# A change to a kernel

A Trainium2 kernel in Tile. Each change is traced through the code before it is run; then its result is given, and at the end why.

## The inputs

From the reference program:

~~~python
D_MODEL = 1024
BATCH = 1
SEQ = 512
DEPTH = 1
MEM_LEN = 256
HEAD_DIM = 64
CONV_CH = D_MODEL // 4
ATTN_HEADS = (3 * D_MODEL // 4) // HEAD_DIM
ATTN_WIDTH = ATTN_HEADS * HEAD_DIM
MIX_WIDTH = CONV_CH + ATTN_WIDTH
IN_WIDTH = 2 * CONV_CH + 3 * ATTN_WIDTH
CONV_KERNEL = 31
DILATED_BRANCHES = ((128, 1), (512, 4), (2048, 16))
ROPE_THETA = 10000.0
MEM_HEADS = 4
MEM_HEAD_DIM = D_MODEL // MEM_HEADS
N_GROUPS = 4
EXPERTS_PER_GROUP = 8
N_EXPERTS = N_GROUPS * EXPERTS_PER_GROUP
TOP_K = 2
EXPERT_FF = D_MODEL // 2
DISPATCH_BLOCK = 256
NORM_EPS = 1e-6
LN_EPS = 1e-5
kernel_name = 'hybrid_conv_dilated_attn_hmoe_encoder'
_drawn_inputs = setup_inputs
def setup_inputs(seed: int = 0) -> dict:
    key = jax.random.key(seed)
    ks = jax.random.split(key, 26)
    f32 = jnp.float32
    D = D_MODEL
    def nrm(k, shape, scale):
        return jax.random.normal(k, shape, f32) * scale
    def gain(k, shape):
        return 1.0 + 0.02 * jax.random.normal(k, shape, f32)
    return {
        'x': jax.random.normal(ks[0], (BATCH, SEQ, D), f32),
        'mem': jax.random.normal(ks[1], (BATCH, MEM_LEN, D), f32),
        'positions': jnp.arange(SEQ, dtype=jnp.int32),
        'mix_norm_g': gain(ks[2], (DEPTH, D)),
        'w_in': nrm(ks[3], (DEPTH, D, IN_WIDTH), D ** -0.5),
        'conv_dw_w': nrm(ks[4], (DEPTH, CONV_KERNEL, CONV_CH), CONV_KERNEL ** -0.5),
        'conv_dw_b': nrm(ks[5], (DEPTH, CONV_CH), 0.02),
        'conv_ln_g': gain(ks[6], (DEPTH, CONV_CH)),
        'conv_ln_b': nrm(ks[7], (DEPTH, CONV_CH), 0.02),
        'conv_out_g': gain(ks[8], (DEPTH, CONV_CH)),
        'attn_out_g': gain(ks[9], (DEPTH, ATTN_WIDTH)),
        'w_out': nrm(ks[10], (DEPTH, MIX_WIDTH, D), MIX_WIDTH ** -0.5),
        'xattn_norm_g': gain(ks[11], (DEPTH, D)),
        'mem_norm_g': gain(ks[12], (DEPTH, D)),
        'w_xq': nrm(ks[13], (DEPTH, D, D), D ** -0.5),
        'w_xk': nrm(ks[14], (DEPTH, D, D), D ** -0.5),
        'w_xv': nrm(ks[15], (DEPTH, D, D), D ** -0.5),
        'w_xo': nrm(ks[16], (DEPTH, D, D), D ** -0.5),
        'moe_norm_g': gain(ks[17], (DEPTH, D)),
        'w_group': nrm(ks[18], (DEPTH, D, N_GROUPS), D ** -0.5),
        'b_group': nrm(ks[19], (DEPTH, N_GROUPS), 0.01),
        'w_router': nrm(ks[20], (DEPTH, D, N_EXPERTS), D ** -0.5),
        'b_router': nrm(ks[21], (DEPTH, N_EXPERTS), 0.01),
        'w1': nrm(ks[22], (DEPTH, N_EXPERTS, D, EXPERT_FF), D ** -0.5),
        'w3': nrm(ks[23], (DEPTH, N_EXPERTS, D, EXPERT_FF), D ** -0.5),
        'w2': nrm(ks[24], (DEPTH, N_EXPERTS, EXPERT_FF, D), EXPERT_FF ** -0.5),
        'final_norm_g': gain(ks[25], (D,)),
    }
def setup_inputs(seed=0):
    import zlib
    import numpy as np
    out = dict(_drawn_inputs(seed))
    spreads = {}
    factors = {'conv_ln_g': 3.106,
     'conv_ln_b': 4.205,
     'conv_out_g': 3.412,
     'attn_out_g': 2.676,
     'xattn_norm_g': 8.0,
     'mem_norm_g': 7.333,
     'b_group': 28.408,
     'b_router': 46.112,
     'final_norm_g': 7.909,
     'moe_norm_g': 8.0}
    for name, (base, spread) in spreads.items():
        noise = np.random.default_rng([zlib.crc32(name.encode()), seed]).standard_normal(out[name].shape)
        drawn = base * np.exp(spread * noise) if base else spread * noise
        out[name] = __import__('jax').numpy.asarray(drawn.astype(out[name].dtype))
    for name, factor in factors.items():
        out[name] = (out[name] * factor).astype(out[name].dtype)
    return out
~~~

## The kernel

This version passes the check below. Parts that the changes do not touch are left out, as marked.

~~~python
from contextlib import ExitStack, contextmanager, nullcontext
import numpy as np
import concourse.bass as bass
import concourse.tile as tile
from concourse import mybir
F32 = mybir.dt.float32
F32R = mybir.dt.float32r
I32 = mybir.dt.int32
BF = mybir.dt.bfloat16
AF = mybir.ActivationFunctionType
ALU = mybir.AluOpType
AX = mybir.AxisListType
PSUM = bass.MemoryType.PSUM
S = 512
D = 1024
NT = S // 128
DC = D // 128
# ... lines 18 to 23 left out
NE = 32
NG = 4
FF = 512
CAP = 64
# ... lines 28 to 30 left out
V_XA, V_MEM, V_MOE, V_DW, V_DB, V_LG, V_LB, V_CO, V_AO, V_FN, V_MIX, V_N = 0, 8, 16, 24, 86, 88, 90, 92, 94, 100, 108, 116
# ... lines 32 to 48 left out
    for _ in range(5):
# ... lines 50 to 54 left out
def rows(ap, n):
    return bass.AP(tensor=ap.tensor, offset=ap.offset, ap=[[0, 128], [1, n]])
def rows2(ap):
    return bass.AP(tensor=ap.tensor, offset=ap.offset, ap=[[2, 128], [256, 4], [1, 2]])
def swapped(c):
    return c & 4 | (c & 1) << 1 | c >> 1 & 1
class K:
# ... lines 62 to 67 left out
        if self.dbg is not None and name in self.dbg:
            self.nc.sync.dma_start(self.dbg[name], ap)
    def ps(self, tag, shape=(128, 512), dt=F32):
        return self.psum.tile(list(shape), dt, tag=tag, name=f"ps_{tag}", bufs=self.PSB[tag])
    def copy(self, out, in_):
        self.flip ^= 1
        if self.flip:
            self.nc.scalar.activation(out, in_, AF.Copy)
        else:
            self.nc.vector.tensor_copy(out, in_)
# ... lines 78 to 93 left out
    def queued(self):
# ... lines 95 to 97 left out
        last = {}
        E = mybir.EngineType
        for i in traced[n:]:
            if i.engine in (E.PE, E.Activation, E.DVE, E.Pool) and not isinstance(i, mybir.InstDMACopy):
                if i.engine in last:
                    self.tc.add_manual_dep(i, last[i.engine].name, mybir.DependencyInfo(
                        mybir.DependencyClass.NoSync, mybir.DependencyReason.DATA), reason="queued")
                last[i.engine] = i
    def mm(self, *args, **kw):
        ins = self.nc.tensor.matmul(*args, **kw)
        return self.tc.keep_in_program_order(ins) if self.ordered else ins
# ... lines 109 to 111 left out
    def mm3(self, out, lhs, rhs, first, last):
        mm = self.mm
        (lh, ll), (rh, rl) = lhs, rhs
        mm(out, lh, rh, start=first, stop=False)
        mm(out, lh, rl, start=False, stop=False)
        mm(out, ll, rh, start=False, stop=last)
# ... lines 118 to 128 left out
            hi = pool.tile([128, 4, 256], F32R, name="whi", tag="whi")
            lo = pool.tile([128, 4, 256], F32R, name="wlo", tag="wlo")
# ... lines 131 to 151 left out
    def setup(self, ctx):
        nc, tc, a = self.nc, self.tc, self.a
        self.PSB = {"pj": 2, "tr": 2, "s": 2, "o": 1, "m": 1}
        self.psum = ctx.enter_context(tc.tile_pool(name="psum", bufs=1, space=PSUM))
        cp = self.cp = ctx.enter_context(tc.tile_pool(name="consts", bufs=1))
# ... lines 157 to 162 left out
        self.inv, self.ident, self.slot = early[:, 0:32], early[:, 32:160], early[:, C_SLOT - C_INV:C_W - C_INV]
        self.ones = cp.tile([128, 128], F32, name="ones")
        self.mhalf = cp.tile([128, 8], F32, name="mhalf")
        self.VT = cp.tile([128, V_N], F32, name="vt")
# ... lines 167 to 215 left out
    def begin(self):
# ... lines 217 to 232 left out
        self.hT = (hi, lo)
# ... lines 234 to 239 left out
        def turned(ps, t):
            for c in (0, 4, 1, 5, 2, 6, 3, 7):
                i = (c // 4) * 2 + t % 2
                nc.tensor.transpose(ps[c % 4][:, i * 128:i * 128 + 128], xs[:, t, c * 128:c * 128 + 128], self.ident)
        def part(ps, g, c):
            p = ps[c % 4][:, (c // 4) * 256:(c // 4) * 256 + 256]
            sl = slice(g * 256, g * 256 + 256)
            self.split(p, hi[:, c, sl], lo[:, c, sl], scale=self.VT[:, V_MIX + c:V_MIX + c + 1])
        def products(g, out, k, which):
            for i in range(2):
                (lh, ll), (rh, rl) = self.tok(self.hT, k, 2 * g + i), w(k)
# ... lines 251 to 255 left out
        with self.queued():
            p = self.ps("pj")
            for i in range(WARM):
                nc.tensor.matmul(p, warm, warm[:].unsqueeze(1).to_broadcast([128, 4, 128]), start=True, stop=True)
            ps = [self.ps(tag) for tag in ("tr", "s", "tr", "s")]
            out = [self.ps("pj") for _ in range(2)]
# ... lines 262 to 274 left out
            ps = [self.ps(tag) for tag in ("o", "m", "tr", "s")]
            out += [self.ps(tag) for tag in ("tr", "s")]
# ... lines 277 to 304 left out
    def tok(self, T, k, t):
        sl = slice(t * 128, t * 128 + 128)
        hi, lo = T
        return hi[:, k, sl], (lo[k // 4][:, k % 4, sl] if isinstance(lo, list) else lo[:, k, sl])
    def conv_products(self):
# ... lines 310 to 316 left out
        for t in range(NT):
            dg = self.at.tile([128, 128], F32, name="dg", tag="ru")
            nc.vector.tensor_scalar(dg, self.ident, self.rs0[:, t:t + 1], 0.5, op0=ALU.mult, op1=ALU.mult)
            nc.tensor.matmul(p[:, t * 128:t * 128 + 128], self.ones, dg, start=True, stop=True)
# ... lines 321 to 323 left out
        for m in range(2):
            p = self.ps("pj")
            for k in range(DC):
                self.mm3(p, wg(k, m * 128, m * 128 + 128), (self.hT[0][:, k, :], self.hT[1][:, k, :]), k == 0, k == DC - 1)
# ... lines 328 to 331 left out
        for m in range(2):
            p = self.ps("pj")
            for k in range(DC):
                self.mm3(p, wa(k, m * 128, m * 128 + 128), (self.hT[0][:, k, :], self.hT[1][:, k, :]), k == 0, k == DC - 1)
            nc.vector.tensor_tensor(self.cpad[:, m, 15:15 + S], p, sg[:, m, :], op=ALU.mult)
    def conv_depthwise(self):
        nc = self.nc
        self.cacc = self.cv.tile([128, 2, S], F32, name="sg")
        w = lambda k, m: self.VT[:, V_DW + 2 * k + m:V_DW + 2 * k + m + 1]
        b = lambda m: self.VT[:, V_DB + m:V_DB + m + 1]
# ... lines 342 to 361 left out
    def conv_finish(self):
# ... lines 363 to 365 left out
        for t in range(NT):
            p = self.ps("m")
            for m in range(2):
                nc.tensor.transpose(p[:, m * 128:m * 128 + 128], self.cacc[:, m, t * 128:t * 128 + 128], self.ident)
# ... lines 370 to 378 left out
        for m in range(2):
            p = self.ps("m")
            for t in range(NT):
                nc.tensor.transpose(p[:, t * 128:t * 128 + 128], z[t][:, m * 128:m * 128 + 128], self.ident)
            nc.vector.tensor_scalar(zz2[:, m, :], p, self.VT[:, V_LG + m:V_LG + m + 1], self.VT[:, V_LB + m:V_LB + m + 1],
                                    op0=ALU.mult, op1=ALU.add)
        for m in range(2):
# ... lines 386 to 388 left out
            self.split(zz2[:, m, :], hi[:, m, :], lo[:, m, :], scale=self.VT[:, V_CO + m:V_CO + m + 1])
# ... lines 390 to 400 left out
    def project_pair(self, j):
        w = self.pair_weights(j)
        out = []
        for t in range(NT):
            p = self.ps("pj")
            for k in range(DC):
                self.mm3(p[:, 0:256], self.tok(self.hT, k, t), w(k), k == 0, k == DC - 1)
            out.append(self.rotated(p, t))
        return out
    def rotated(self, p, t):
# ... lines 411 to 414 left out
        cos = self.cs[:, t, :].unsqueeze(1).to_broadcast([128, 8, 32])
        sin = self.sn[:, t, :].unsqueeze(1).to_broadcast([128, 8, 32])
# ... lines 417 to 423 left out
    def project_v(self, g, w=None):
        w = w or self.v_weights(g)
        out = []
        for t in range(NT):
            p = self.ps("pj")
            for k in range(DC):
                self.mm3(p[:, 0:256], self.tok(self.hT, k, t), w(k), k == 0, k == DC - 1)
            v = self.at.tile([128, 256], F32, name="v", bufs=8)
            self.nc.scalar.activation(v, p[:, 0:256], AF.Copy, scale=self.rs0[:, t:t + 1])
            out.append(v)
        return out
    def pair_operands(self, qr):
        nc = self.nc
        own = (slice(0, 64), slice(64, 128))
# ... lines 438 to 440 left out
        for src, hi in ((0, qs), (2, ks)):
            p = self.ps("tr")
            for t in range(NT):
                nc.tensor.transpose(p[:, t * 128:t * 128 + 128], qr[t][:, src:src + 2, :].rearrange("p x f -> p (x f)"),
                                    self.ident)
            for i in range(2):
                a, b = own[i], own[1 - i]
                nc.scalar.activation(hi[i][a, :], p[a, :], AF.Copy)
                if src == 0:
                    nc.vector.tensor_tensor(hi[i][b, :], p[a, :], hi[i][a, :].bitcast(F32), op=ALU.subtract)
                else:
                    nc.scalar.activation(hi[i][b, :], p[a, :], AF.Copy)
                    nc.vector.tensor_tensor(kl[i][a, :], p[a, :], hi[i][a, :].bitcast(F32), op=ALU.subtract)
        return [(qs[i], ks[i], kl[i]) for i in range(2)]
    def low_keys(self):
# ... lines 456 to 458 left out
        for i in range(2):
            b = slice(64 - 64 * i, 128 - 64 * i)
# ... lines 461 to 483 left out
    def head_transposed(self, ws):
        pt = []
        for t in range(NT):
            p2 = self.ps("tr")
            for kt in range(NT):
                self.nc.tensor.transpose(p2[:, kt * 128:kt * 128 + 128], ws[t][:, kt * 128:kt * 128 + 128], self.ident)
            if t % 2 == 0:
                pt.append(self.at.tile([128, NT, 256], F32, name="pt", bufs=4))
            self.copy(pt[-1][:, :, (t % 2) * 128:(t % 2) * 128 + 128], p2.rearrange("p (a b) -> p a b", a=NT))
        return pt
    def attend_out(self, j, pts, v):
# ... lines 495 to 503 left out
        self.split(o, self.aT[0][:, 2 + j, :], self.aT[1][:, 2 + j, :], scale=self.VT[:, V_AO + j:V_AO + j + 1])
# ... lines 505 to 513 left out
    def column_sums(self, src, name):
        p = self.ps("m")
        for t in range(NT):
            self.nc.tensor.matmul(p[:, t:t + 1], src[:, t * 128:t * 128 + 128], self.ones[:, 0:1], start=True, stop=True)
# ... lines 518 to 520 left out
    def mem_transposed(self):
        nc = self.nc
        m = [self.wst.tile([128, D], F32, name="mem", tag="wst") for _ in range(2)]
# ... lines 524 to 530 left out
        self.rsqrt(rs, ss, 1.0 / D, 1e-6)
        for t in range(2):
            nc.scalar.activation(m[t], m[t], AF.Copy, scale=rs[:, t:t + 1])
        for c in range(DC):
            p = self.ps("m")
            for t in range(2):
                nc.tensor.transpose(p[:, t * 128:t * 128 + 128], m[t][:, c * 128:c * 128 + 128], self.ident)
            self.split(p[:, 0:ML], T[:, 0, c, :], T[:, 1, c, :], scale=self.VT[:, V_MEM + c:V_MEM + c + 1])
        self.memT = T
    def mem_keys(self):
        T = self.memT
        self.KT = self.act.tile([128, 2, DC, ML], F32R, name="KmT", tag="act")
        for u in range(4):
            w = self.wunit([(self.a["w_xk"][0], u * 256, 256)])
            for m in range(2):
                p = self.ps("pj")
# ... lines 547 to 549 left out
    def mem_values(self, u):
        T = self.memT
        if u == 0:
            self.Vm = self.act.tile([128, 2, 2, D], F32R, name="Vm", tag="act")
        w = self.wunit([(self.a["w_xv"][0], u * 256, 256)])
        for t in range(2):
            p = self.ps("pj")
# ... lines 557 to 560 left out
    def mix_unit(self, u, w, t, at={}):
        nc = self.nc
        p = self.ps(("pj", "s")[t % 2])
# ... lines 564 to 569 left out
    def cross_unit(self, u, w, t, at={}):
        p = self.ps(("pj", "s")[t % 2])
# ... lines 572 to 577 left out
    def residual(self, name, unit, tiles, pool, before=None):
# ... lines 579 to 587 left out
        tiles(lambda u, t, at={}: unit(u, w[u - 2], t, at), drop)
    def half_transposed(self, t, b, tag, between=None):
        p = self.ps(tag)
        for c in range(4):
            if c == 2 and between:
                between()
# ... lines 594 to 599 left out
    def mix_out(self, pool):
# ... lines 601 to 603 left out
        lo = [self.xk.tile([128, 4, S], F32R, name="h2T_lo", tag="x8", bufs=4) for _ in range(2)]
        ss = self.sf.tile([128, NT, 2], F32, name="ss2", bufs=1)
        def half_done(t, b):
            p = self.half_transposed(t, b, "tr")
            sl = slice(t * 128, t * 128 + 128)
            self.split(p, hi[:, b * 4:b * 4 + 4, sl], lo[b][:, :, sl])
# ... lines 610 to 623 left out
        self.rsqrt(self.rs2, self.rs2, 1.0 / D, 1e-6)
# ... lines 625 to 628 left out
    def cross_queries(self, h):
# ... lines 630 to 633 left out
        ps = [self.ps(tag) for tag in (("o", "m") if h == 0 else ("pj", "pj"))]
        n = 2 if h == 0 else 1
        for i in range(n):
            sl = slice(i * S // n, (i + 1) * S // n)
            for m in range(2):
                for k in range(DC):
                    self.mm3(ps[m][:, sl], w(k, m * 128, m * 128 + 128),
                             (self.h2T[0][:, k, sl], self.h2T[1][k // 4][:, k % 4, sl]), k == 0, k == DC - 1)
# ... lines 642 to 644 left out
    def cross_softmax(self, h):
        nc = self.nc
        pw = []
        for t in range(NT):
            p = self.ps("s")
            for c in range(2):
                cc = 2 * h + c
                q, sl = self.qT[h // 2], slice(t * 128, t * 128 + 128)
                qq = (q[:, 0, cc % 4, sl], q[:, 1, cc % 4, sl])
# ... lines 654 to 666 left out
    def cross_turned(self, pw):
        nc = self.nc
        pts = []
        for kt in range(2):
            p = self.ps("tr")
            for t in range(NT):
                nc.tensor.transpose(p[:, t * 128:t * 128 + 128], pw[t][:, kt * 128:kt * 128 + 128], self.ident)
# ... lines 674 to 678 left out
    def cross_values(self, h, pts):
        if h == 0:
            self.oT = [self.xk.tile([128, 2, DC, 128], F32R, name="oT", tag="x8", bufs=4) for _ in range(NT)]
# ... lines 682 to 690 left out
    def cross_out(self, loads):
# ... lines 692 to 696 left out
        self.G = self.xm.tile([128, NT, NE], F32, name="G")
        self.M = self.xm.tile([128, NT, NE], BF, name="M")
        self.RK = self.xm.tile([128, NT, NE], F32, name="RK")
        lgs = self.rt.tile([128, NT, 36], F32, name="lg", bufs=1)
        hTs, logits, ranks = {}, {}, {}
        def turned(t, b, between=None):
            p = self.half_transposed(t, b, "tr", between)
            hTs[t, b] = hT = self.rh.tile([128, 4, 128], F32, name="hmT")
            copied = nc.scalar.activation(hT, p, AF.Copy)
            with self.behind(copied):
                self.half_squares(self.rw, t, b, ss)
        def routed(t, b):
            hT = hTs.pop((t, b))
            if b == 0:
                logits[t] = self.ps(("m", "o")[t % 2])
            for k in range(4):
                self.mm(logits[t][:, 0:36], hT[:, k, :], self.wr[:, b * 4 + k, :], start=b == 0 and k == 0,
                        stop=b == 1 and k == 3)
            if b == 1:
                self.oT[t] = None
                self.hm.append(self.xk.tile([128, 2, D], F32R, name="hm", tag="x8", bufs=4))
                ranks[t] = self.route_tile(t, logits.pop(t), ss, rs, lgs)
        def tiles(unit, drop):
            do = lambda f, *args: (lambda: f(*args))
            rank = lambda t: ranks[t]()
            with self.in_order():
# ... lines 723 to 736 left out
                add, self.gathered = self.first_gather()
# ... lines 738 to 750 left out
    def route_tile(self, t, p, ss, rs, lgs):
# ... lines 752 to 757 left out
        self.rsqrt(r, r, 1.0 / D, 1e-6)
        lg = lgs[:, t, :]
        V.scalar_tensor_tensor(lg, p[:, 0:36], r, self.br, op0=ALU.mult, op1=ALU.add)
        rev = self.C[:, C_REV - C_LT:C_REV - C_LT + NE]
        gl, el = lg[:, 0:NG], lg[:, NG:NG + NE]
        def keys(v, m, n, name):
            k, key = one(name + "k"), row(name + "key", n)
            V.scalar_tensor_tensor(key, v, m, rev[:, 0:n], op0=ALU.is_equal, op1=ALU.mult)
# ... lines 766 to 774 left out
        em = row("em", NE)
        by_group = lambda v: v.rearrange("p (g e) -> p g e", g=NG)
        masked(by_group(em), by_group(el), pen[:].unsqueeze(2).to_broadcast([128, NG, NE // NG]), m1)
        key1, k1 = keys(em, m1, NE, "a")
        no1 = row("no1", NE)
        V.tensor_scalar(no1, key1, k1, -2.0 * BIG, op0=ALU.is_equal, op1=ALU.mult)
        masked(em, em, no1, m2)
        key2, k2 = keys(em, m2, NE, "b")
        oh2 = row("oh2", NE)
        V.tensor_scalar(oh2, key2, k2, None, op0=ALU.is_equal)
        M = self.M[:, t, :]
        V.scalar_tensor_tensor(M, no1, 0.0, oh2, op0=ALU.is_lt, op1=ALU.add)
        with self.tc.high_priority(offset=-60 if t < NT - 1 else 0):
            h = self.xacc[:, t, :]
            for b in range(2):
                c = slice(b * 512, b * 512 + 512)
# ... lines 791 to 795 left out
                else:
                    hn = self.rh.tile([128, 512], F32, name="hn", tag="hmT")
                    nc.scalar.activation(parts(hn[:]), turned, AF.Copy, scale=r)
# ... lines 799 to 813 left out
        def rank():
            p = self.ps(("m", "o")[t % 2])
            for t0 in range(t):
                self.mm(p[:, 0:NE], self.onesb, self.M[:, t0, :], start=t0 == 0, stop=False)
            self.mm(p[:, 0:NE], self.LTb, M, start=t == 0, stop=True)
            V.scalar_tensor_tensor(self.RK[:, t, :], p[:, 0:NE], 1.0, M, op0=ALU.add, op1=ALU.mult)
        return rank
    def counts(self):
        nc = self.nc
        p = self.ps("o")
        for t in range(NT):
            nc.tensor.matmul(p[:, 0:NE], self.onesb, self.M[:, t, :], start=t == 0, stop=t == NT - 1)
        cm = self.xm.tile([128, 1], F32, name="cm")
        nc.vector.tensor_reduce(cm, p[:, 0:NE], AX.X, ALU.max)
# ... lines 828 to 831 left out
    def load(self, count=1):
        for _ in range(count):
            n = self.loaded
            while n in FIRST:
                n += 1
            if n >= len(PIECES):
                return
            self.loaded = n + 1
            left = len(PIECES) - n
            if left > 4:
                self.fetch(n, self.region(n))
            elif left == 1:
                for j in range(2):
                    for k in range(4):
                        c0 = 512 + j * 256
                        w = self.a["w2"][0, NE - 2:NE, k * 128:k * 128 + 128, c0:c0 + 256]
                        self.nc.sync.dma_start(self.last_piece(j, k), w.rearrange("e p f -> p e f"))
    def fetch(self, n, to):
        pr, kind, k, e = PIECES[n]
        if e is None:
            w = self.a["w2"][0, 2 * pr:2 * pr + 2, k * 128:k * 128 + 128, 0:512].rearrange("e p f -> p e f")
            self.nc.sync.dma_start(to, w)
            return
        w = self.a[("w1", "w3", "w2")[kind]][0, 2 * pr + e]
        if kind < 2:
# ... lines 857 to 860 left out
    def load_first(self, i):
        n = FIRST[i]
        self.first[n] = to = self.wsp.tile([128, 2, 512], F32, name="first", tag=("whi", "wlo")[i > 1])
        self.fetch(n, to[:])
    def region(self, n):
        return self.ring[(n - sum(f < n for f in FIRST)) % len(self.ring)]
    def piece(self, *which):
        n = PIECES.index(which)
        return self.first.pop(n)[:] if n in FIRST else self.region(n)
    def last_piece(self, j, k):
        r = self.region(len(PIECES) - 4 + 2 * j + k // 2)
        return r[:, k % 2, :].rearrange("p (e f) -> p e f", e=2)
    def hot(self, oh, d, t):
        self.nc.vector.tensor_tensor(oh[:, t, :].rearrange("p (e s) -> p e s", s=CAP),
                                     self.iota[:].unsqueeze(1).to_broadcast([128, 4, CAP]),
                                     self.RK[:, t, 4 * d:4 * d + 4].unsqueeze(2).to_broadcast([128, 4, CAP]), op=ALU.is_equal)
    def take(self, p, oh, cc, t, start, stop):
        for i in range(2):
            self.mm(p[:, cc % 2 * 256:cc % 2 * 256 + 256], self.hm[t][:, i, cc * 128:cc * 128 + 128], oh[:, t, :],
                    start=start and i == 0, stop=stop and i == 1)
    def put(self, xT, p, cc):
        g = self.gmo[:, swapped(cc):swapped(cc) + 1]
        src = p[:, cc % 2 * 256:cc % 2 * 256 + 256]
        if cc // 2 % 2:
            self.nc.scalar.activation(xT[cc // 4][:, cc % 4, :], src, AF.Copy, scale=g)
        else:
            self.nc.vector.tensor_scalar(xT[cc // 4][:, cc % 4, :], src, g, None, op0=ALU.mult)
    def slots(self):
        return (self.mr.tile([128, NT, 4 * CAP], F32R, name="onehot", bufs=1),
                lambda: [self.wsp.tile([128, 4, 4 * CAP], F32, name="xT", tag="whi") for _ in range(2)])
    def first_gather(self):
        oh, xT = self.slots()
        ps = [self.ps(tag) for tag in ("tr", "s", "s", "tr")]
        def add(t, chunks=range(DC)):
            if chunks[0] == 0:
                self.hot(oh, 0, t)
            for cc in chunks:
                self.take(ps[cc // 2], oh, cc, t, t == 0 and cc % 2 == 0, t == NT - 1 and cc % 2 == 1)
        def end():
            x = xT()
            put = lambda chunks: [self.put(x, ps[cc // 2], cc) for cc in chunks]
            def rest():
                add(NT - 1, range(DC // 2, DC))
                put(range(DC // 2, DC))
# ... lines 905 to 912 stand in the diff
                    self.take(p, oh, cc, t, t == 0, t == NT - 1)
            for cc in (2 * b, 2 * b + 1):
                self.put(xT, p, cc)
    def by_expert(self):
        nc = self.nc
        p = self.ps("m")
        for t in range(NT):
            self.turn(p[0:NE, t * 128:t * 128 + 128], self.RK[:, t, :])
        self.RT = self.mx.tile([128, S], BF, name="rkT")
        nc.gpsimd.memset(self.RT, 0.0)
        nc.vector.tensor_copy(self.RT[0:NE, :], p[0:NE, :])
        self.idb = self.mx.tile([128, NE], BF, name="idb")
        nc.vector.tensor_copy(self.idb, self.ident[:, 0:NE])
        self.Ghl = self.mx.tile([128, NT, NE // 4, 2, 4], F32R, name="ghl")
        for t in range(NT):
# ... lines 928 to 934 stand in the diff
                self.mm(p[:, 0:8], oh[:, t, j * 128:j * 128 + 128], self.Ghl[:, t, d].rearrange("p i e -> p (i e)"),
                        start=t == 0, stop=t == NT - 1)
            for i in range(2):
                q, e = slice(i * 64, i * 64 + 64), 2 * j + i
# ... lines 939 to 988 stand in the diff
                for i in range(2):
                    self.mm(ps[h][i * 64:i * 64 + 64, :], hT[:, k, i * 64:i * 64 + 64], w[i][:, h, :],
                            start=k == 0, stop=k == 3)
            self.load(2)
        out = []
        for h in range(2):
            ys = self.wsp.tile([128, 2, 512], F32R, name="ys", tag="wlo")
            self.gated(ys, ps[h], gt, 512)
            out.append(ys)
        return out
    def gated(self, ys, p, gt, n, before=None):
        nc = self.nc
        nc.scalar.activation(ys[:, 0, 0:n], p[:, 0:n], AF.Copy, scale=gt)
        if before:
            before()
        nc.vector.scalar_tensor_tensor(ys[:, 1, 0:n], p[:, 0:n], gt, ys[:, 0, 0:n].bitcast(F32), op0=ALU.mult,
                                       op1=ALU.subtract)
    def outputs(self, w, hT, gt, n, ys, before=None):
        p = self.ps("s")
        for k in range(4):
            for i in range(2):
                self.mm(p[i * 64:i * 64 + 64, 0:n], hT[:, k, i * 64:i * 64 + 64], w(i, k),
# ... lines 1011 to 1016 stand in the diff
            then(t)
    def scatter_tile(self, t, parts, c0, n, tags):
        ops = [(ct, ys[:, i, 0:n]) for ct, ys in parts for i in range(2)]
        p = self.ps(tags[t % len(tags)])
        for j, (ct, y) in enumerate(ops):
# ... lines 1022 to 1065 stand in the diff
            w = ((lambda e, k: self.piece(pr, 2, k, None)[:, e, :]) if j == 0 else
                 (lambda e, k: self.last_piece(j - 1, k)[:, e, :]))
            ys = self.outputs(w, hT, gt, c1 - c0, y2[j % 2], before)
            return [(ct, ys)], c0, c1 - c0, ("o", "m", "tr", "tr")
        steps = {0: [(0, 0)], 1: [(1, 0)], 2: [(0, 1), (2, 0), (1, 1)],
# ... lines 1071 to 1076 stand in the diff
        with self.queued():
            last = out(2, lambda: self.scatter_tile(0, *todo))
            for t in range(1, NT):
                self.scatter_tile(t, *todo)
            self.finish_part(0, 0, 512, [NT - 1])
            self.finish_part(1, 512, 768, range(NT))
# ... lines 1083 to 1100 stand in the diff
        nc = self.nc
        for t in tiles:
            x = self.xacc[:, t, c0:c1]
            nc.scalar.activation(self.fj[:, 0:c1 - c0], x, AF.Square, scale=1.0 / 32.0,
                                 accum_out=self.fss[:, t, j:j + 1])
            if j == 0:
                nc.gpsimd.tensor_tensor(self.fo[t][:, 0:512], x, self.fg[:, 0:512], op=ALU.mult)
    def finish_step(self, step, t):
        nc = self.nc
        x, r, s2 = self.xacc[:, t, 768:D], self.frs[:, t:t + 1], self.fss[:, t, 2:3]
        if step == 0:
            nc.vector.tensor_tensor_reduce(self.fk[:, 0:256], x, x, 1.0 / D, 1e-6, ALU.mult, ALU.add, s2)
        elif step == 1:
            nc.vector.tensor_scalar(r, s2, self.fss[:, t, 0:1], self.fss[:, t, 1:2], op0=ALU.add, op1=ALU.add)
            nc.gpsimd.tensor_tensor(r, r, self.mhalf[:, 0:1], op=ALU.pow)
        else:
            fo = self.fo[t]
            nc.scalar.activation(fo[:, 0:512], fo[:, 0:512], AF.Copy, scale=r)
            nc.vector.scalar_tensor_tensor(fo[:, 512:D], self.xacc[:, t, 512:D], r, self.fg[:, 512:D],
                                           op0=ALU.mult, op1=ALU.mult)
            nc.sync.dma_start(self.a["out"][0, t * 128:t * 128 + 128, :], fo)
    def overflow(self, pool):
        nc, tc, a = self.nc, self.tc, self.a
        go = pool.tile([128, NT, NE], F32, name="go")
        hT = self.act.tile([128, DC, S], F32, name="ohT", tag="act")
        for t in range(NT):
            nc.vector.scalar_tensor_tensor(go[:, t, :], self.RK[:, t, :], CAP + 0.5, self.G[:, t, :],
                                           op0=ALU.is_ge, op1=ALU.mult)
            h = pool.tile([128, D], F32, name="oh")
            nc.vector.tensor_tensor(h, self.hm[t][:, 0, :].bitcast(F32), self.hm[t][:, 1, :].bitcast(F32), op=ALU.add)
            for b in range(2):
                p = self.ps("tr")
                for c in range(4):
                    cc = b * 4 + c
                    nc.tensor.transpose(p[:, c * 128:c * 128 + 128], h[:, cc * 128:cc * 128 + 128], self.ident)
                for c in range(4):
                    cc = swapped(b * 4 + c)
                    nc.vector.tensor_scalar(hT[:, cc, t * 128:t * 128 + 128], p[:, c * 128:c * 128 + 128],
                                            self.gmo[:, cc:cc + 1], None, op0=ALU.mult)
        with tc.For_i(0, NE, 1) as e:
            w1 = self.act.tile([128, DC, FF], F32, name="ow1", tag="act")
            w3 = self.act.tile([128, DC, FF], F32, name="ow3", tag="act")
            w2 = pool.tile([128, FF // 128, D], F32, name="ow2")
# ... lines 1144 to 1152 left out
            for f in range(FF // 128):
                ps = []
                for w, tag in ((w1, "pj"), (w3, "s")):
                    p = self.ps(tag)
                    for k in range(DC):
                        nc.tensor.matmul(p, w[:, k, f * 128:f * 128 + 128], hT[:, k, :], start=k == 0, stop=k == DC - 1)
                    ps.append(p)
                nc.scalar.activation(sT[:, f, :], ps[0], AF.Silu)
                nc.vector.tensor_tensor(sT[:, f, :], sT[:, f, :], ps[1], op=ALU.mult)
            for t in range(NT):
                for nh in range(2):
                    p = self.ps("pj")
# ... lines 1165 to 1169 left out
    def finish(self, pool):
        nc = self.nc
        fg = pool.tile([128, D], F32, name="ofg")
        nc.sync.dma_start(fg, rows(self.a["final_norm_g"], D))
        for t in range(NT):
            o = pool.tile([128, D], F32, name="fo", bufs=1)
            ss = self.sm.tile([128, 1], F32, name="nss", bufs=2)
            rs = self.sm.tile([128, 1], F32, name="nrs", bufs=2)
            nc.scalar.activation(o, self.xacc[:, t, :], AF.Square, accum_out=ss)
            self.rsqrt(rs, ss, 1.0 / D, 1e-6)
            nc.vector.scalar_tensor_tensor(o, self.xacc[:, t, :], rs, fg, op0=ALU.mult, op1=ALU.mult)
            nc.sync.dma_start(self.a["out"][0, t * 128:t * 128 + 128, :], o)
    def run(self, ctx):
        nc, tc, a = self.nc, self.tc, self.a
        self.sm = ctx.enter_context(tc.tile_pool(name="small", bufs=2))
# ... lines 1185 to 1187 left out
        self.wsp = sctx.enter_context(tc.tile_pool(name="wsp", bufs=4))
# ... lines 1189 to 1191 left out
        with tc.tile_pool(name="conv", bufs=1, side="right") as self.cv, \
                tc.tile_pool(name="att", bufs=2, side="right") as self.at:
# ... lines 1194 to 1196 left out
            nc.gpsimd.memset(self.ones, 1.0)
# ... lines 1198 to 1242 left out
        self.xacc = xm.tile([128, NT, D], F32, name="xacc")
        with tc.tile_pool(name="w2", bufs=2, side="right") as w2:
            self.mix_out(w2)
        self.qT = {}
        with tc.tile_pool(name="xp", bufs=2, side="right") as self.xp:
# ... lines 1248 to 1263 left out
        region = lambda pool, n, tag=None: pool.tile([128, n, 2, 512], F32, name="ring", tag=tag or "ring")
# ... lines 1265 to 1268 left out
        self.rh = rctx.enter_context(tc.tile_pool(name="rows", bufs=2, side="right"))
# ... lines 1270 to 1273 left out
        nc.sync.dma_start(self.wr[:, :, NG:NG + NE], a["w_router"][0].rearrange("(k p) e -> p k e", p=128))
        nc.sync.dma_start(self.br[:, 0:NG], rows(a["b_group"], NG))
        nc.sync.dma_start(self.br[:, NG:NG + NE], rows(a["b_router"], NE))
        nc.gpsimd.tensor_tensor(self.wr, self.wr, self.VT[:, V_MOE:V_MOE + 8].unsqueeze(2).to_broadcast([128, DC, 36]),
                                op=ALU.mult)
        self.C = rt.tile([128, C_INV - C_LT], F32, name="cst", bufs=1)
        nc.sync.dma_start(self.C, a["const"][:, C_LT:C_INV])
        self.iota = xm.tile([128, CAP], F32, name="iota")
        nc.sync.dma_start(self.iota, a["const"][:, C_IOTA:C_IOTA + CAP])
        self.onesb = xm.tile([128, 128], BF, name="onesb")
        nc.gpsimd.memset(self.onesb, 1.0)
        self.LTb = rt.tile([128, 128], BF, name="ltb", bufs=1)
        nc.gpsimd.tensor_copy(self.LTb, self.C[:, 0:128])
        self.ring, self.loaded, self.first, self.halves = [], 0, {}, {}
        for pool, n, tag in ((r1, RING1, None),) + ((self.act, 4, "act"),) * 5:
            self.add_regions(region(pool, n, tag))
        for i in range(len(self.ring)):
            self.load()
        def loads(i):
            if i == 0:
                for _ in range(3):
                    self.add_regions(region(self.wst, 1, "wst"))
                    self.load()
            else:
                for k in ((0, 1, 2, 3), (4, 5))[i - 1]:
                    self.load_first(k)
        self.cross_out(loads)
        rctx.close()
        wctx.close()
        self.mx = mctx.enter_context(tc.tile_pool(name="mx", bufs=1))
        for i in range(RING2):
# ... lines 1305 to 1316 stand in the diff
        sctx.close()
        with tc.If(count > CAP):
            with tc.tile_pool(name="over", bufs=1) as pool:
                self.overflow(pool)
                self.finish(pool)
# ... lines 1322 to 1333 stand in the diff
NAMES = ["x", "mem", "positions", "mix_norm_g", "w_in", "conv_dw_w", "conv_dw_b", "conv_ln_g", "conv_ln_b",
         "conv_out_g", "attn_out_g", "w_out", "xattn_norm_g", "mem_norm_g", "w_xq", "w_xk", "w_xv", "w_xo",
         "moe_norm_g", "w_group", "b_group", "w_router", "b_router", "w1", "w3", "w2", "final_norm_g"]
def build(tc, a, dbg=None):
    with ExitStack() as ctx:
        k = K(tc, a, dbg)
        k.setup(ctx)
        k.run(ctx)
        k.dump("VT", k.VT[:])
        k.dump("cs", k.cs[:])
        k.dump("sn", k.sn[:])
HAS_OUT = True
def kernel(**inputs):
    import concourse.bacc as bacc
    from concourse.bass_utils import run_bass_kernel_spmd
    nc = bacc.Bacc("TRN2", target_bir_lowering=False, num_devices=1)
    arrays, a = {}, {}
    for name in NAMES + ["const"]:
        v = constants() if name == "const" else np.ascontiguousarray(inputs[name])
        arrays[f"in_{name}_dram"] = v
        a[name] = nc.dram_tensor(f"in_{name}_dram", v.shape, mybir.dt.from_np(v.dtype), kind="ExternalInput").ap()
    a["out"] = nc.dram_tensor("out_0_dram", (1, S, D), F32, kind="ExternalOutput").ap()
    with tile.TileContext(nc, schedule_with_timeline_sim=True) as tc:
        build(tc, a)
    r = run_bass_kernel_spmd(nc, [arrays], core_ids=[0])
    return r.results[0]["out_0_dram"]
~~~

## The check

Each version is built for the chip and then run in the instruction-level simulator with its race detector on. The run must end, and the outputs must be finite and agree with the reference within bounds. A version can fail by a data race, a semaphore race, a deadlock, NaN or inf, wrong values, a read of memory that it has not written, or a refusal by the build. The simulator fills memory that was never written with NaN and refuses most reads of bytes that still belong to an earlier tile. Tile gives a tile its slot at its first write; tiles of one tag take their slots in the order in which the code first writes them, while other ready work may be reordered; a deadlock over slots is found when the kernel is built.

## Change 1, to the kernel above

~~~diff
--- before.py
+++ after.py
@@ -905,8 +905,8 @@
             put(range(DC // 2))
             return oh, x, rest
         return add, end
-    def gather4(self, d, oh, xT):
-        for b, tag in enumerate(("s", "s", "pj", "pj")):
+    def gather4(self, d, oh, xT, tags):
+        for b, tag in tags:
             p = self.ps(tag)
             for cc in (2 * b, 2 * b + 1):
                 for t in range(NT):
@@ -928,7 +928,7 @@
             G = self.G[:, t, :].rearrange("p (d e) -> p d e", e=4)
             self.split(G, self.Ghl[:, t, :, 0, :], self.Ghl[:, t, :, 1, :])
     def slot_gates(self, d, oh):
-        gt = self.sm.tile([128, 2], F32, name="gt", bufs=2)
+        gt = self.sm.tile([128, 2], F32, name="gt", bufs=3)
         for j in range(2):
             p = self.ps(("o", "m")[j])
             for t in range(NT):
@@ -939,50 +939,55 @@
                 self.nc.scalar.activation(gt[q, j:j + 1], p[q, e:e + 1], AF.Copy)
                 self.nc.vector.tensor_tensor(gt[q, j:j + 1], gt[q, j:j + 1], p[q, 4 + e:5 + e], op=ALU.add)
         return gt
-    def one_hots(self, pr, ct):
+    def ranks_spread(self, pr):
+        p = self.ps("tr")
         for i in range(2):
+            e = 2 * pr + i
+            self.mm(p[i * 64:i * 64 + 64, :], self.idb[:, e:e + 1].to_broadcast([128, 64]), self.RT, start=True, stop=True)
+        return p
+    def one_hots(self, d, tag):
+        ct = self.wsp.tile([128, 2, 512], F32R, name="ct", tag=tag)
+        ps = [self.ranks_spread(2 * d + j) for j in range(2)]
+        for j in range(2):
+            self.nc.vector.tensor_scalar(ct[:, j, :], ps[j], self.slot, None, op0=ALU.is_equal)
+        return ct
+    def experts_up(self, pr, xT, tag, rest=None):
+        nc = self.nc
+        j, s0 = pr % 2, pr % 2 * 128
+        hs = [self.ps(tag) for _ in range(2)]
+        for k2 in range(DC // 2):
+            if rest is not None and k2 == 1:
+                rest()
+            for kind in range(2):
+                w = [self.piece(pr, kind, k2, e) for e in range(2)]
+                for k in (2 * k2, 2 * k2 + 1):
+                    for i in range(2):
+                        self.mm(hs[kind][i * 64:i * 64 + 64, :],
+                                xT[k // 4][:, swapped(k) % 4, s0 + i * 64:s0 + i * 64 + 64], w[i][:, k % 2, :],
+                                start=k == 0, stop=k == DC - 1)
+                self.load(sum(PIECES.index((pr, kind, k2, e)) not in FIRST for e in range(2)))
+                del w
+        if j == 0:
+            self.sl = self.wsp.tile([128, 2, 512], F32, name="sl", tag="whi")
+        sl = self.sl[:, j, :]
+        nc.scalar.activation(sl, hs[0], AF.Silu)
+        nc.vector.tensor_tensor(sl, sl, hs[1], op=ALU.mult)
+    def hidden_turned(self, pairs):
+        for pr in pairs:
+            j, d = pr % 2, pr // 2
+            if j == 0:
+                self.eT[d % 2] = self.wsp.tile([128, 2, 512], F32, name="eT", tag=("whi", "wlo")[d % 2])
             p = self.ps("tr")
-            e = 2 * pr + i
-            self.mm(p, self.idb[:, e:e + 1].to_broadcast([128, 128]), self.RT, start=True, stop=True)
-            q = slice(i * 64, i * 64 + 64)
-            self.nc.vector.tensor_scalar(ct[q, :], p[q, :], self.slot[q, :], None, op0=ALU.is_equal)
-    def experts_up(self, d, xT, rest=None):
-        nc = self.nc
-        for j in range(2):
-            pr, s0 = 2 * d + j, j * 128
-            hs = [self.ps(("pj", "s")[j]) for _ in range(2)]
-            for k2 in range(DC // 2):
-                if rest is not None and j == 0 and k2 == 1:
-                    rest()
-                for kind in range(2):
-                    w = [self.piece(pr, kind, k2, e) for e in range(2)]
-                    for k in (2 * k2, 2 * k2 + 1):
-                        for i in range(2):
-                            self.mm(hs[kind][i * 64:i * 64 + 64, :],
-                                    xT[k // 4][:, swapped(k) % 4, s0 + i * 64:s0 + i * 64 + 64], w[i][:, k % 2, :],
-                                    start=k == 0, stop=k == DC - 1)
-                    self.load(sum(PIECES.index((pr, kind, k2, e)) not in FIRST for e in range(2)))
-                    del w
-            if j == 0:
-                self.sl = self.wsp.tile([128, 2, 512], F32, name="sl", tag="whi")
-            sl = self.sl[:, j, :]
-            nc.scalar.activation(sl, hs[0], AF.Silu)
-            nc.vector.tensor_tensor(sl, sl, hs[1], op=ALU.mult)
-    def hidden_turned(self):
-        if self.eT is None:
-            self.eT = self.wsp.tile([128, 2, 512], F32, name="eT", tag="whi")
-        for j in range(2):
-            p = self.ps("pj")
             for c in range(4):
                 self.turn(p[:, c * 128:c * 128 + 128], self.sl[:, j, c * 128:c * 128 + 128])
-            self.copy(self.eT[:, j, :], p)
-        self.sl = None
-    def hidden(self, j):
-        return self.eT[:, j, :].rearrange("p (a b) -> p a b", a=4)
+            self.copy(self.eT[d % 2][:, j, :], p)
+            if j == 1:
+                self.sl = None
+    def hidden(self, pr):
+        return self.eT[pr // 2 % 2][:, pr % 2, :].rearrange("p (a b) -> p a b", a=4)
     def experts_down(self, pr, gt):
-        j = pr % 2
-        hT = self.hidden(j)
-        ps = [self.ps(tag) for tag in (("tr", "tr"), ("o", "m"))[j]]
+        hT = self.hidden(pr)
+        ps = [self.ps(tag) for tag in ("o", "m")]
         for k in range(4):
             w = [self.piece(pr, 2, k, e) for e in range(2)]
             for h in range(2):
@@ -1011,6 +1016,9 @@
                         start=k == 0, stop=k == 3)
         self.gated(ys, p, gt, n, before)
         return ys
+    def scatter_pair(self, ct, ys, tags):
+        for i in range(2 * NT):
+            self.scatter_tile(i % NT, [(ct, ys[i // NT])], i // NT * 512, 512, tags[i:i + 1])
     def scatter(self, parts, c0, n, tags, then=lambda t: None):
         for t in range(NT):
             self.scatter_tile(t, parts, c0, n, tags)
@@ -1022,44 +1030,59 @@
             self.mm(p[:, 0:n], ct[:, t * 128:t * 128 + 128], y, start=j == 0, stop=j == len(ops) - 1)
         xs = self.xacc[:, t, c0:c0 + n]
         self.nc.vector.tensor_tensor(xs, xs, p[:, 0:n], op=ALU.add)
-    def experts(self, oh, xT, rest):
-        self.sl = self.eT = None
+    def experts(self, gathered):
+        self.sl, self.eT = None, [None, None]
+        oh, xT, rest = gathered
+        gathered.clear()
+        near, far = ("s", "s", "pj", "pj", "tr", "tr", "s", "s"), ("s", "s", "tr", "tr", "o", "m", "s", "s")
+        end = ("pj", "pj", "tr", "tr", "o", "m", "pj", "pj")
         with self.in_order():
-            gt, ys = None, []
-            for d in range(NE // 4):
-                self.experts_up(d, xT, rest if d == 0 else None)
-                last = d == NE // 4 - 1
+            gt = None
+            for d in range(NE // 4 - 1):
+                self.experts_up(2 * d, xT, "pj", rest)
+                rest = None
+                self.experts_up(2 * d + 1, xT, "s")
                 if d == 0:
                     now = self.slot_gates(0, oh)
+                for t in range(NT):
+                    self.hot(oh, d + 1, t)
                 if d:
-                    ys = [self.experts_down(2 * d - 2 + j, gt[:, j:j + 1]) for j in range(2)]
-                gt = now
-                self.hidden_turned()
-                if not last:
-                    for t in range(NT):
-                        self.hot(oh, d + 1, t)
-                    self.gather4(d + 1, oh, xT)
+                    ct = self.one_hots(d - 1, "wlo")
+                    ys = self.experts_down(2 * d - 2, gt[:, 0:1])
+                self.gather4(d + 1, oh, xT, ((0, "pj"), (1, "pj")))
+                self.hidden_turned((2 * d, 2 * d + 1))
+                nxt = self.slot_gates(d + 1, oh)
                 if d:
-                    ct = self.wsp.tile([128, 2, 512], F32R, name="ct", tag="whi")
-                    for j in range(2):
-                        self.one_hots(2 * d - 2 + j, ct[:, j, :])
-                if not last:
-                    now = self.slot_gates(d + 1, oh)
+                    self.scatter_pair(ct[:, 0, :], ys, near)
+                    ys = None
+                    ys = self.experts_down(2 * d - 1, gt[:, 1:2])
+                    self.eT[(d - 1) % 2] = None
+                self.gather4(d + 1, oh, xT, ((2, "pj"), (3, "pj")))
                 if d:
-                    for h in range(2):
-                        self.scatter([(ct[:, j, :], ys[j][h]) for j in range(2)], h * 512, 512, ("tr", "o", "tr", "m"))
+                    self.scatter_pair(ct[:, 1, :], ys, far)
                     ys = ct = None
+                gt, now = now, nxt
+            n = NE // 2 - 4
+            self.experts_up(n + 2, xT, "pj")
+            ct = self.one_hots(n // 2, "wlo")
+            ys = self.experts_down(n, gt[:, 0:1])
+            self.hidden_turned((n + 2,))
+            self.scatter_pair(ct[:, 0, :], ys, near)
+            ys = None
+            ys = self.experts_down(n + 1, gt[:, 1:2])
+            self.eT[n // 2 % 2] = None
+            self.experts_up(n + 3, xT, "s")
             xT = None
-            ct = self.wsp.tile([128, 2, 512], F32R, name="ct", tag="whi")
-            for j in range(2):
-                self.one_hots(NE // 2 - 2 + j, ct[:, j, :])
-            y = self.experts_down(NE // 2 - 2, gt[:, 0:1])
-            for h in range(2):
-                self.scatter([(ct[:, 0, :], y[h])], h * 512, 512, ("tr", "o", "tr", "m"))
-        self.experts_last(NE // 2 - 1, self.hidden(1), ct[:, 1, :], gt[:, 1:2])
-    def experts_last(self, pr, hT, ct, gt):
+            self.scatter_pair(ct[:, 1, :], ys, end)
+            ys = ct = None
+            self.hidden_turned((n + 3,))
+            ct = self.one_hots(n // 2 + 1, "whi")
+            ys = self.experts_down(n + 2, now[:, 0:1])
+        self.experts_last(n + 3, self.hidden(n + 3), ct[:, 1, :], now[:, 1:2],
+                          lambda: self.scatter_pair(ct[:, 0, :], ys, end))
+    def experts_last(self, pr, hT, ct, gt, between):
         self.finish_begin()
-        y2 = [self.wsp.tile([128, 2, 512], F32R, name="y2", tag="wlo") for _ in range(2)]
+        y2 = [self.wsp.tile([128, 2, 512], F32R, name="y2", tag="whi") for _ in range(2)]
         groups = [(0, 512), (512, 768), (768, 1024)]
         def out(j, before=None):
             c0, c1 = groups[j]
@@ -1071,6 +1094,7 @@
                  3: [(0, 2), (2, 1), (1, 2), (0, 3), (2, 2), (1, 3), (2, 3)]}
         with self.in_order():
             first = out(0)
+            between()
             todo = out(1)
             self.scatter(*first)
         self.finish_part(0, 0, 512, range(NT - 1))
@@ -1083,18 +1107,11 @@
             self.scatter(*last, lambda t: [self.finish_step(*s) for s in steps.get(t, ())])
     def finish_begin(self):
         nc = self.nc
-        r = [self.region(PIECES.index((NE // 2 - 3, 2, k, e))) for k in range(4) for e in range(2)]
-        flat = [v.rearrange("p a b -> p (a b)") for v in r[0:6]]
-        self.fg, dg, self.fo = flat[0], flat[1], flat[2:6]
-        self.fj, self.fk = r[6][:, 0, :], r[6][:, 1, :]
-        for i in range(2):
-            p = self.ps("pj")
-            for c in range(4):
-                d = dg[:, i * 512 + c * 128:i * 512 + c * 128 + 128]
-                v = V_FN + i * 4 + c
-                nc.vector.tensor_scalar(d, self.ident, self.VT[:, v:v + 1], None, op0=ALU.mult)
-                nc.tensor.matmul(p[:, c * 128:c * 128 + 128], self.ones, d, start=True, stop=True)
-            nc.scalar.activation(self.fg[:, i * 512:i * 512 + 512], p, AF.Copy)
+        r = [self.region(PIECES.index((NE // 2 - 1, 0, k, e))) for k in range(1, 4) for e in range(2)]
+        flat = [v.rearrange("p a b -> p (a b)") for v in r[0:5]]
+        self.fg, self.fo = flat[0], flat[1:5]
+        self.fj, self.fk = r[5][:, 0, :], r[5][:, 1, :]
+        nc.sync.dma_start(self.fg, rows(self.a["final_norm_g"], D))
         self.fss = self.xm.tile([128, NT, 3], F32, name="fss")
         self.frs = self.sm.tile([128, NT], F32, name="frs", bufs=1)
     def finish_part(self, j, c0, c1, tiles):
@@ -1305,12 +1322,11 @@
             r2 = mctx.enter_context(tc.tile_pool(name=f"ring2_{i}", bufs=1))
             self.add_regions(region(r2, 1))
             self.load()
-        oh, xT, rest = self.gathered()
+        gathered = list(self.gathered())
         self.counts()
         count = nc.values_load(self.cnt[0:1, 0:1], min_val=0, max_val=S)
         self.by_expert()
-        self.experts(oh, xT, rest)
-        del oh, xT, rest
+        self.experts(gathered)
         self.sl = self.eT = None
         self.ring = self.fo = self.fg = self.fj = self.fk = None
         mctx.close()
@@ -1322,12 +1338,13 @@
 WARM = 8
 RING1, RING2 = 4, 2
 FIRST = (15, 28, 29, 30, 31, 32)
-PIECES = []
-for _d in range(NE // 4 + 1):
-    if _d < NE // 4:
-        PIECES += [(2 * _d + j, kind, k, e) for j in range(2) for k in range(4) for kind in range(2) for e in range(2)]
-    if _d > 0:
-        PIECES += [(2 * _d - 2 + j, 2, k, e) for j in range(2) for k in range(4) for e in range(2)]
+UP = lambda pr: [(pr, kind, k, e) for k in range(4) for kind in range(2) for e in range(2)]
+DOWN = lambda pr: [(pr, 2, k, e) for k in range(4) for e in range(2)]
+PIECES = UP(0) + UP(1)
+for _p in range(2, NE // 2 - 2, 2):
+    PIECES += UP(_p) + UP(_p + 1) + DOWN(_p - 2) + DOWN(_p - 1)
+_p = NE // 2 - 4
+PIECES += UP(_p + 2) + DOWN(_p) + DOWN(_p + 1) + UP(_p + 3) + DOWN(_p + 2) + DOWN(_p + 3)
 PIECES[-8:] = [(NE // 2 - 1, 2, k, None) for k in range(8)]
 KDVE = 19
 TA, TB, TC = 2, 5, 6
~~~

### Trace

1. The diff in order.
   - `gather4` takes (chunk, tag) pairs.
   - `gt` goes from 2 to 3 buffers.
   - `ranks_spread`/`one_hots` build `ct` with two 64-row matmuls per "tr" bank.
   - `experts_up` handles one pair; `hidden_turned` handles a list of pairs and has `eT[0]` in tag whi, `eT[1]` in wlo.
   - `experts_down` always uses banks "o","m".
   - `scatter_pair` is new: eight single-pair scatters.
   - `experts` is rescheduled; `experts_last` gains `between` and puts `y2` in whi.
   - `finish_begin` takes other ring regions and loads `fg` by DMA.
   - `run` passes a list; `PIECES` is reordered.

2. Piece order against consumption. Printed uses: UP(0), UP(1) at d=0; at d=1 UP(2), UP(3), DOWN(0), DOWN(1); at d=6 UP(12), UP(13), DOWN(10), DOWN(11); then UP(14), DOWN(12), DOWN(13), UP(15), DOWN(14), DOWN(15). The list has `range(2, 14, 2)` and the same tail. Inside `experts_up` the order is k2, kind, e, as in `UP`. Total 16·16 + 16·8 = 384. `FIRST` 15 and 28..31 stay in UP(0) and UP(1), and 32 is UP(2)'s first, all as before. Every load follows the read of the piece it replaces, so the ring cannot stall itself.

3. Ring regions in `finish_begin`. Regions: RING1 4, act 5·4 = 20, wst 3, RING2 2, so 29. UP(15) occupies 352..367, so kind 0 with k=1..3 is 356, 357, 360, 361, 364, 365. Less six FIRST and modulo 29: 2, 3, 6, 7, 10, 11. Could a last w2 piece share one? Pieces 376..383 become 370..377, that is 22..28 and 0. DOWN(14), 368..375, gives 14..21. Disjoint. k=0 would have met region 0's neighbourhood (352 gives 27, 353 gives 28), but `range(1, 4)` skips it. The six regions were last read in `experts_up(15)`, earlier in program order, so Tile orders the DMA after those reads.

4. New `fg`. `nc.sync.dma_start(self.fg, rows(self.a["final_norm_g"], D))` writes [128, 1024] fp32 with a zero-step source, which may repeat. It writes all columns before `finish_part` reads `self.fg[:, 0:512]`. `fo` is four 1024-wide views, `fj` and `fk` are 512-wide; the uses need at most 512 and 256. `dg` has no remaining reader in the printed lines. Closed.

5. Slots of wlo (4). At start FIRST holds four: 29, 30, 31, 32. UP(1) frees three, and UP(2)'s first trip at d=1 frees the last before `ct`. d=1: `ct` 1, `ys` 3, `eT[1]` 4; the scatter and `ys = None` return to 2; second `ys` 4; after the end only `eT[1]`. d=2: `eT[1]`, `ct`, `ys` = 4; `eT[0]` is whi; then `ys` is dropped and remade, 4; `eT[1] = None`. d=6 acts as d=2. Tail: `ct` + `ys` 3, `eT[1]` for pair 14 makes 4, `ys` dropped and remade 4; all but `eT[1]` released; `experts_down(14)` makes 3. Never five.

6. Slots of whi (4). Start: two FIRST (15, 28) and two `xT`. `sl` comes after piece 15 is consumed: 4. `eT[0]` comes after 28 is consumed: 4. d=1: `xT`×2, `eT[0]`, `sl` = 4, and `sl` leaves in `hidden_turned` before `eT[0]` leaves. d=2: `xT`, `sl`, new `eT[0]` = 4. After d=6 `eT[0]` holds pairs 12 and 13; `sl` of pair 14 makes 4. `eT[0] = None` precedes UP(15), which writes the existing `sl[:, 1, :]`. Do the `xT` tiles really go before `ct` and `y2` (2+1+2 would be five)? The last use of `xT` is `experts_up(n + 3, xT, "s")`, which comes before `ct` and `y2` in the code. Then `sl` goes, and `ct` + two `y2` make 3. No slot cycle.

7. PSUM tags. `one_hots` holds two "tr" at once, bufs 2. `experts_up` holds two "pj" or two "s". `experts_down` holds "o" and "m" while nothing else is allocated; `slot_gates` before it has finished with each. `scatter_tile` gets `tags[i:i + 1]`, length 1, so `t % 1` is 0; both lists have eight entries. In `between`, `end` uses pj, tr, o, m while `outputs` used "s". At d=0 the gather's tr and s banks are last read in `rest()`, which runs at k2=1 of pair 0, before "s" at pair 1 and "tr" in `hidden_turned`. Closed.

8. `gt` lifetimes. d=0: `now` = group 0, `nxt` = group 1, then `gt`=0, `now`=1. At d the live ones are d-1, d and d+1: three, equal to bufs. After d=6 `gt` = 6 serves pairs 12 and 13, `now` = 7 serves 14 and 15. Column `j` matches pair parity.

9. One-hot order. `hot(oh, d + 1)` follows `slot_gates(0, oh)` and `rest()` at d=0. `slot_gates(d + 1)` and both `gather4` halves then read group d+1; the next overwrite is one trip later. Does `gather4` overwrite `xT` too soon? Its first call comes after `experts_up(2d + 1)`, the last reader of group d. Chunks 0, 1 fill `xT[0]` and chunks 2, 3 fill `xT[1]`, all eight cc before the next `experts_up`. Each bank's even-cc group ends before the odd group starts, so the bit clearing the Trainium skill's PSUM page describes for a bank loses nothing.

10. `ranks_spread`. `p[0:64]` and `p[64:128]` each start their own group, in different quadrants; the PSUM page has `first_mm` clear only the quadrants written. The whole bank is written, so the full-height `tensor_scalar` reads no stale rows; per partition it compares the same expert with the same `slot`. One PSUM input into SBUF is legal on the vector engine. `RT` and `idb` come from `by_expert`, run earlier.

11. `eT` indexing. `hidden(pr)` reads `eT[pr // 2 % 2][:, pr % 2]`. At d=1 pair 0 reads `eT[0]` while `hidden_turned((2, 3))` fills `eT[1]`; pair 1 still reads `eT[0]` before it becomes None. Pair 14 fills `eT[1][:, 0]`, pair 15 `eT[1][:, 1]`; both are read afterwards. `ct[:, 0]` and `ct[:, 1]` match pairs 2d-2 and 2d-1, in the tail too. Every pair is scattered once, 15 by `experts_last`.

12. Weighing. The riskiest access is the reuse of tag whi at the end, closed by the last uses of `xT` and `sl`, which come before `ct` and `y2`; next is the reused regions, closed by 2, 3, 6, 7, 10, 11 against 22..28 and 0. Left-out bodies such as `turn` and `in_order` leave a little doubt. The expectation is a clean run.

Verdict before the run: it passes the check (chance of passing: 84 in 100).

### Result

The version passed the check. It also gave the right result on a Trainium2 chip.

## Why change 1 passed

A near version deadlocked:

~~~text
DeadlockException: Deadlock detected!
Tile gt_6615 (needed by I-6621, InstActivation from kernel.py::939) is waiting for a slot of tag 'gt' (without tag= or offset=, a tile's tag is its name) of pool 'small' (bufs=2); all of that tag's slots are held by gt_6284, gt_6358.
Tile ps_o_6666 (needed by I-6668, InstMatmult from kernel.py::107) is waiting for a slot of tag 'o' of pool 'psum' (bufs=1); all of that tag's slots are held by ps_o_6616.
If the tiles on a line above must be live at the same time, raise bufs= for their tag or give some of them another tag.
  line 1373, in kernel: with tile.TileContext(nc, schedule_with_timeline_sim=True) as tc:
~~~

From that version to this one:

~~~diff
--- before.py
+++ after.py
@@ -929,5 +929,5 @@
             self.split(G, self.Ghl[:, t, :, 0, :], self.Ghl[:, t, :, 1, :])
     def slot_gates(self, d, oh):
-        gt = self.sm.tile([128, 2], F32, name="gt", bufs=2)
+        gt = self.sm.tile([128, 2], F32, name="gt", bufs=3)
         for j in range(2):
             p = self.ps(("o", "m")[j])
@@ -1108,8 +1108,8 @@
     def finish_begin(self):
         nc = self.nc
-        r = [self.region(PIECES.index((NE // 2 - 1, 0, k, e))) for k in range(4) for e in range(2)]
+        r = [self.region(PIECES.index((NE // 2 - 1, 0, k, e))) for k in range(1, 4) for e in range(2)]
         flat = [v.rearrange("p a b -> p (a b)") for v in r[0:5]]
         self.fg, self.fo = flat[0], flat[1:5]
-        self.fj, self.fk = r[6][:, 0, :], r[6][:, 1, :]
+        self.fj, self.fk = r[5][:, 0, :], r[5][:, 1, :]
         nc.sync.dma_start(self.fg, rows(self.a["final_norm_g"], D))
         self.fss = self.xm.tile([128, NT, 3], F32, name="fss")
~~~

The place where the near version stopped is tag `gt`. From d=1 to d=6, three gate tiles are alive. `nxt = self.slot_gates(d + 1, oh)` writes group d+1 while `now` still belongs to group d. Group d-1 must live on, because `ys = self.experts_down(2 * d - 1, gt[:, 1:2])` comes later in the code. `gt = self.sm.tile([128, 2], F32, name="gt", bufs=3)` gives exactly three slots.

With `bufs=2` the build stopped. `gt_6615` waited while `gt_6284` and `gt_6358` held both slots, likely groups 2, 0 and 1 at d=1. The writer of `gt_6615` is the activation that empties the bank of `slot_gates`, likely `ps_o_6616`. That bank therefore stayed held, and `ps_o_6666`, likely the "o" bank of the second `experts_down`, could not start. That call is the last reader of the oldest `gt`, so the circle closes. The rule is the message's: tiles live together need as many slots.

The second hunk closes another place. With `range(4)`, `r[0]` and `r[1]` would be ring regions 27 and 28, which hold pieces 381 and 382 of the last w2 weights, and the `fg` DMA would overwrite region 27 before `out` reads it. Not run: the near version gave no program.

The trace in hindsight. Step 7 speaks of both lists, but there are three, `near`, `far` and `end`, and each has eight entries. Step 8 decided it: it counted "three, equal to bufs", and the near version shows that two slots deadlock. Step 3 also closed the second place the near version had open, with regions 2, 3, 6, 7, 10, 11 against 22 to 28 and 0; the passing version does not have that overlap.

Step 12 ranked tag whi as the riskiest. The near run bears on `gt` only, but the pass settles that whi and wlo find slots in four. The ring of 29 in step 3 rests partly on the unprinted `add_regions`; the pass agrees with it without proving it. The doubt over the unprinted `turn` and `in_order` is settled for this build.

To carry over. When a schedule moves the producer of the next group ahead of the last reader of the oldest, count the tiles of that tag alive at the producer's first write against `bufs`. When scratch is laid over ring regions, compute which pieces still unread share them.
